# Start-up reordering: row norms per tile, convolution weights loaded and multiplied by contraction slice, and the time-step chain moved into the convolution phase

A Trainium2 kernel in raw Bass, reviewed for correctness before it was run.

## The reference

~~~python
import math
import jax, jax.numpy as jnp
from jax import lax
import numpy as np
D_MODEL = 1024
BATCH = 1
SEQ = 512
DEPTH = 1
GRID_W = 64
HEAD_DIM = 64
ATTN_WIDTH = D_MODEL // 2
N_ATTN_HEADS = ATTN_WIDTH // HEAD_DIM
N_KV_HEADS = N_ATTN_HEADS // 4
KV_WIDTH = N_KV_HEADS * HEAD_DIM
SSM_WIDTH = D_MODEL // 2
SSM_HEAD_DIM = 64
SSM_HEADS = SSM_WIDTH // SSM_HEAD_DIM
SSM_GROUPS = 2
SSM_STATE = 128
SSM_CHUNK = 128
CONV_K = 5
XBC_WIDTH = SSM_WIDTH + 2 * SSM_GROUPS * SSM_STATE
D_MIX = ATTN_WIDTH + SSM_WIDTH
IN_SPLITS = (ATTN_WIDTH,
             ATTN_WIDTH + KV_WIDTH,
             ATTN_WIDTH + 2 * KV_WIDTH,
             ATTN_WIDTH + 2 * KV_WIDTH + SSM_WIDTH,
             ATTN_WIDTH + 2 * KV_WIDTH + SSM_WIDTH + XBC_WIDTH)
IN_WIDTH = IN_SPLITS[-1] + 2 * SSM_HEADS
Q_BLOCK = 128
ROPE_THETA = 10000.0
ROPE_AXIS_DIM = HEAD_DIM // 2
N_EXPERTS = 32
TOP_K = 4
D_EXPERT = D_MODEL
SWIGLU_LIMIT = 7.0
SWIGLU_ALPHA = 1.702
MOE_BLOCK = 128
EPS = 1e-6
kernel_name = "hymba_ssd_axial_gqa_moe_encoder"
def rms_norm(x, gain):
    xf = x.astype(jnp.float32)
    y = xf * lax.rsqrt(jnp.mean(xf * xf, axis=-1, keepdims=True) + EPS)
    return (y * gain.astype(jnp.float32)).astype(x.dtype)
def axial_rope_tables(seq_len):
    rows = seq_len // GRID_W
    row = jnp.repeat(jnp.arange(rows, dtype=jnp.float32), GRID_W)
    col = jnp.tile(jnp.arange(GRID_W, dtype=jnp.float32), rows)
    inv_freq = ROPE_THETA ** (-jnp.arange(0, ROPE_AXIS_DIM, 2, dtype=jnp.float32) / ROPE_AXIS_DIM)
    ang_r = row[:, None] * inv_freq
    ang_c = col[:, None] * inv_freq
    return jnp.cos(ang_r), jnp.sin(ang_r), jnp.cos(ang_c), jnp.sin(ang_c)
def rope_1d(x, cos, sin):
    x1, x2 = jnp.split(x, 2, axis=-1)
    c = cos[:, None, :].astype(x.dtype)
    s = sin[:, None, :].astype(x.dtype)
    return jnp.concatenate([x1 * c - x2 * s, x2 * c + x1 * s], axis=-1)
def axial_rope(x, tables):
    cr, sr, cc, sc = tables
    return jnp.concatenate([rope_1d(x[..., :ROPE_AXIS_DIM], cr, sr),
                            rope_1d(x[..., ROPE_AXIS_DIM:], cc, sc)], axis=-1)
def block_attention(q, k, v):
    b, l, h, d = q.shape
    g = h // N_KV_HEADS
    nb = l // Q_BLOCK
    scale = 1.0 / math.sqrt(d)
    qb = q.reshape(b, nb, Q_BLOCK, N_KV_HEADS, g, d).transpose(1, 0, 2, 3, 4, 5)
    def one_block(qi):
        s = jnp.einsum('bqkgd,bskd->bkgqs', qi, k).astype(jnp.float32) * scale
        p = jax.nn.softmax(s, axis=-1).astype(v.dtype)
        return jnp.einsum('bkgqs,bskd->bqkgd', p, v)
    o = lax.map(one_block, qb)
    return o.transpose(1, 0, 2, 3, 4, 5).reshape(b, l, h * d)
def ssd_chunked(x, dt, a, bm, cm):
    b, l, h, p = x.shape
    n = bm.shape[-1]
    c = l // SSM_CHUNK
    x = x.reshape(b, c, SSM_CHUNK, h, p)
    dt = dt.reshape(b, c, SSM_CHUNK, h)
    bm = bm.reshape(b, c, SSM_CHUNK, h, n)
    cm = cm.reshape(b, c, SSM_CHUNK, h, n)
    a_cum = jnp.cumsum(jnp.moveaxis(dt * a, 2, -1), axis=-1)
    xdt = x * dt[..., None]
    seg = a_cum[..., :, None] - a_cum[..., None, :]
    tri = jnp.tril(jnp.ones((SSM_CHUNK, SSM_CHUNK), dtype=bool))
    decay = jnp.exp(jnp.where(tri, seg, -jnp.inf))
    cb = jnp.einsum('bcqhn,bcshn->bchqs', cm, bm)
    y_diag = jnp.einsum('bchqs,bcshp->bcqhp', cb * decay, xdt)
    decay_to_end = jnp.exp(a_cum[..., -1:] - a_cum)
    states = jnp.einsum('bcshn,bchs,bcshp->bchpn', bm, decay_to_end, xdt)
    chunk_decay = jnp.exp(a_cum[..., -1])
    def step(carry, inp):
        st, dec = inp
        return carry * dec[..., None, None] + st, carry
    init = jnp.zeros((b, h, p, n), jnp.float32)
    _, prev = lax.scan(step, init, (jnp.moveaxis(states, 1, 0), jnp.moveaxis(chunk_decay, 1, 0)))
    prev = jnp.moveaxis(prev, 0, 1)
    y_off = jnp.einsum('bcqhn,bchpn,bchq->bcqhp', cm, prev, jnp.exp(a_cum))
    return (y_diag + y_off).reshape(b, l, h, p)
def ssm_branch(z, xbc, dt_raw, conv_w, conv_b, dt_bias, a_log, d_skip, norm_gain):
    b, l, _ = xbc.shape
    f32 = jnp.float32
    xbc = lax.conv_general_dilated(xbc, conv_w[:, None, :].astype(xbc.dtype), window_strides=(1,),
                                   padding=[(CONV_K // 2, CONV_K // 2)],
                                   dimension_numbers=('NWC', 'WIO', 'NWC'),
                                   feature_group_count=XBC_WIDTH) + conv_b
    xbc = jax.nn.silu(xbc)
    xs, bm, cm = jnp.split(xbc, [SSM_WIDTH, SSM_WIDTH + SSM_GROUPS * SSM_STATE], axis=-1)
    rep = SSM_HEADS // SSM_GROUPS
    xs = xs.reshape(b, l, SSM_HEADS, SSM_HEAD_DIM).astype(f32)
    bm = jnp.repeat(bm.reshape(b, l, SSM_GROUPS, SSM_STATE).astype(f32), rep, axis=2)
    cm = jnp.repeat(cm.reshape(b, l, SSM_GROUPS, SSM_STATE).astype(f32), rep, axis=2)
    dt = jax.nn.softplus(dt_raw.astype(f32).reshape(b, l, 2, SSM_HEADS) + dt_bias.astype(f32))
    a = -jnp.exp(a_log.astype(f32))
    y_fwd = ssd_chunked(xs, dt[:, :, 0], a[0], bm, cm)
    flip = lambda t: jnp.flip(t, axis=1)
    y_bwd = flip(ssd_chunked(flip(xs), flip(dt[:, :, 1]), a[1], flip(bm), flip(cm)))
    y = y_fwd + y_bwd + xs * d_skip.astype(f32)[:, None]
    y = y.reshape(b, l, SSM_WIDTH) * jax.nn.silu(z.astype(f32))
    y = rms_norm(y.reshape(b, l, SSM_GROUPS, SSM_WIDTH // SSM_GROUPS),
                 norm_gain.reshape(SSM_GROUPS, SSM_WIDTH // SSM_GROUPS))
    return y.reshape(b, l, SSM_WIDTH).astype(z.dtype)
def moe_ffn(h, w_router, b_router, w_gate, b_gate, w_up, b_up, w_down, b_down):
    b, l, d = h.shape
    t = h.reshape(-1, d)
    n_tok = t.shape[0]
    logits = (t @ w_router + b_router).astype(jnp.float32)
    top_val, top_idx = lax.top_k(logits, TOP_K)
    top_w = jax.nn.softmax(top_val, axis=-1)
    n_assign = n_tok * TOP_K
    flat_e = top_idx.reshape(-1)
    flat_tok = jnp.repeat(jnp.arange(n_tok, dtype=jnp.int32), TOP_K)
    flat_w = top_w.reshape(-1)
    counts = jnp.bincount(flat_e, length=N_EXPERTS)
    padded = (counts + MOE_BLOCK - 1) // MOE_BLOCK * MOE_BLOCK
    pad_end = jnp.cumsum(padded)
    pad_start = pad_end - padded
    start = jnp.cumsum(counts) - counts
    order = jnp.argsort(flat_e)
    sorted_e = flat_e[order]
    dest = pad_start[sorted_e] + jnp.arange(n_assign) - start[sorted_e]
    n_rows = n_assign + N_EXPERTS * MOE_BLOCK
    row_tok = jnp.zeros((n_rows,), jnp.int32).at[dest].set(flat_tok[order])
    row_w = jnp.zeros((n_rows,), jnp.float32).at[dest].set(flat_w[order])
    n_blocks = n_rows // MOE_BLOCK
    block_e = jnp.minimum(jnp.searchsorted(pad_end, jnp.arange(n_blocks) * MOE_BLOCK, side='right'),
                          N_EXPERTS - 1)
    xs = t[row_tok].reshape(n_blocks, MOE_BLOCK, d)
    def expert_block(args):
        xb, e = args
        g = xb @ w_gate[e] + b_gate[e]
        u = xb @ w_up[e] + b_up[e]
        g = jnp.minimum(g, SWIGLU_LIMIT)
        u = jnp.clip(u, -SWIGLU_LIMIT, SWIGLU_LIMIT)
        act = g * jax.nn.sigmoid(SWIGLU_ALPHA * g) * (u + 1.0)
        return act @ w_down[e] + b_down[e]
    ys = lax.map(expert_block, (xs, block_e)).reshape(n_rows, d)
    out = jnp.zeros_like(t).at[row_tok].add(ys * row_w[:, None].astype(t.dtype))
    return out.reshape(b, l, d)
def setup_inputs(seed: int = 0) -> dict:
    key = jax.random.key(seed)
    ks = jax.random.split(key, 24)
    f32 = jnp.float32
    nrm = lambda k, shape, s: jax.random.normal(k, shape, f32) * s
    gain = lambda k, shape: 1.0 + 0.02 * jax.random.normal(k, shape, f32)
    dt0 = jnp.exp(jax.random.uniform(ks[7], (DEPTH, 2, SSM_HEADS), f32) * (math.log(0.1) - math.log(0.001)) + math.log(0.001))
    return {
        "x": nrm(ks[0], (BATCH, SEQ, D_MODEL), 1.0),
        "norm_mix": gain(ks[1], (DEPTH, D_MODEL)),
        "w_in": nrm(ks[2], (DEPTH, D_MODEL, IN_WIDTH), D_MODEL ** -0.5),
        "q_norm": gain(ks[3], (DEPTH, HEAD_DIM)),
        "k_norm": gain(ks[4], (DEPTH, HEAD_DIM)),
        "conv_w": nrm(ks[5], (DEPTH, CONV_K, XBC_WIDTH), CONV_K ** -0.5),
        "conv_b": nrm(ks[6], (DEPTH, XBC_WIDTH), 0.02),
        "dt_bias": dt0 + jnp.log(-jnp.expm1(-dt0)),
        "a_log": jnp.log(jax.random.uniform(ks[8], (DEPTH, 2, SSM_HEADS), f32, 1.0, 16.0)),
        "d_skip": gain(ks[9], (DEPTH, SSM_HEADS)),
        "ssm_norm": gain(ks[10], (DEPTH, SSM_WIDTH)),
        "attn_norm": gain(ks[11], (DEPTH, ATTN_WIDTH)),
        "w_out": nrm(ks[12], (DEPTH, D_MIX, D_MODEL), D_MIX ** -0.5),
        "norm_ffn": gain(ks[13], (DEPTH, D_MODEL)),
        "w_router": nrm(ks[14], (DEPTH, D_MODEL, N_EXPERTS), D_MODEL ** -0.5),
        "b_router": nrm(ks[15], (DEPTH, N_EXPERTS), 0.01),
        "w_gate": nrm(ks[16], (DEPTH, N_EXPERTS, D_MODEL, D_EXPERT), D_MODEL ** -0.5),
        "b_gate": nrm(ks[17], (DEPTH, N_EXPERTS, D_EXPERT), 0.01),
        "w_up": nrm(ks[18], (DEPTH, N_EXPERTS, D_MODEL, D_EXPERT), D_MODEL ** -0.5),
        "b_up": nrm(ks[19], (DEPTH, N_EXPERTS, D_EXPERT), 0.01),
        "w_down": nrm(ks[20], (DEPTH, N_EXPERTS, D_EXPERT, D_MODEL), D_EXPERT ** -0.5),
        "b_down": nrm(ks[21], (DEPTH, N_EXPERTS, D_MODEL), 0.01),
    }
def reference(x, norm_mix, w_in, q_norm, k_norm, conv_w, conv_b, dt_bias, a_log, d_skip,
              ssm_norm, attn_norm, w_out, norm_ffn, w_router, b_router, w_gate, b_gate,
              w_up, b_up, w_down, b_down):
    b, l, _ = x.shape
    rope = axial_rope_tables(l)
    for i in range(DEPTH):
        hn = rms_norm(x, norm_mix[i])
        proj = hn @ w_in[i]
        q, k, v, z, xbc, dt_raw = jnp.split(proj, IN_SPLITS, axis=-1)
        q = axial_rope(rms_norm(q.reshape(b, l, N_ATTN_HEADS, HEAD_DIM), q_norm[i]), rope)
        k = axial_rope(rms_norm(k.reshape(b, l, N_KV_HEADS, HEAD_DIM), k_norm[i]), rope)
        v = v.reshape(b, l, N_KV_HEADS, HEAD_DIM)
        attn = rms_norm(block_attention(q, k, v), attn_norm[i])
        ssm = ssm_branch(z, xbc, dt_raw, conv_w[i], conv_b[i], dt_bias[i], a_log[i],
                         d_skip[i], ssm_norm[i])
        x = x + jnp.concatenate([attn, ssm], axis=-1) @ w_out[i]
        x = x + moe_ffn(rms_norm(x, norm_ffn[i]), w_router[i], b_router[i], w_gate[i], b_gate[i],
                        w_up[i], b_up[i], w_down[i], b_down[i])
    return x
_drawn_inputs = setup_inputs
def setup_inputs(seed=0):
    import zlib
    import numpy as np
    out = dict(_drawn_inputs(seed))
    spreads = {}
    factors = {'d_skip': 13.317, 'b_router': 2.782, 'b_gate': 8.0, 'b_up': 24.381, 'b_down': 8.0}
    for name, (base, spread) in spreads.items():
        noise = np.random.default_rng([zlib.crc32(name.encode()), seed]).standard_normal(out[name].shape)
        drawn = base * np.exp(spread * noise) if base else spread * noise
        out[name] = __import__('jax').numpy.asarray(drawn.astype(out[name].dtype))
    for name, factor in factors.items():
        out[name] = (out[name] * factor).astype(out[name].dtype)
    return out
~~~

## The kernel before

This version passed the check below.

Parts that the change does not touch are left out, as marked.

~~~python
import concourse.bass as bass
from concourse import mybir
from collections import namedtuple
from contextlib import ExitStack
import numpy as np
F32 = mybir.dt.float32
F32R = mybir.dt.float32r
I32 = mybir.dt.int32
U32 = mybir.dt.uint32
ALU = mybir.AluOpType
ACT = mybir.ActivationFunctionType
AX = mybir.AxisListType
P = 128
SEQ, DM = 512, 1024
NT = SEQ // P
KT = DM // P
HD = 64
NH, NKV = 8, 2
SH, SG, SN = 8, 2, 128
HPG = SH // SG
AW = NH * HD
KVW = NKV * HD
SW = SH * HD
GW = SW // SG
XBC = SW + 2 * SG * SN
CONV = 5
# ... lines 27 to 29 left out
INW = DT0 + 2 * SH
CT = XBC // P
NE, TOPK = 32, 4
DE = DM
EPS = 1e-6
LIMIT, ALPHA = 7.0, 1.702
GRID_W = 64
IW = 52
KP = 2
PIECES = KT // KP
NRING = 17
SLOT = 4096
NQ = 4
QW = DM // NQ
TOK = 32
MAX_GROUPS = 4
MAX_OVER = NE + SEQ * TOPK // P
GROUP = 16
FAR = 8192.0
RANK_GROUPS = [3, 3] + [5] * 2 + [4] * 3 + [3] * 7 + [2] * 15 + [1] * 3
FIXED = 2
PACE = 2.65
# ... lines 52 to 60 left out
RANK_AT = positions()
GROUPS_AT = [RANK_GROUPS[r] for r in RANK_AT]
# ... lines 63 to 71 left out
VISITS, AT = visits()
NV = len(VISITS)
OVER_TABLE = ("o", None, 0)
# ... lines 75 to 107 left out
TURNING = turning_uses()
UNITS = product_units()
STREAM = weight_stream()
SETS = 3
RING_AT = (0, 1, 16, 4, 5, 14, 15, 6, 7, 8, 9, 12, 13, 2, 3, 10, 11)
OVER_USES = [("d", 0), ("r", 0), ("x", 0), ("x", 1), ("a", 0), ("a", 1)]
C_LE, C_GE, C_GT, C_LT, C_ID, C_ONE, C_IOTA = (n * P for n in range(7))
C_REP = 7 * P
C_GM = C_REP + P
C_EPS = C_GM + MAX_GROUPS
C_ROW = C_EPS + 1
C_Q4 = C_ROW + 1
C_QB = C_Q4 + 1
C_RK = C_QB + 1
C_CAP = C_RK + 1
C_KCOL = C_CAP + 1
C_KROW = C_KCOL + 1
C_TOK = C_KROW + NE
C_FOLD = C_TOK + NT
C_COS = C_FOLD + 2 * SH
C_SIN = C_COS + NT * HD
C_END = C_SIN + NT * HD
# ... lines 130 to 147 left out
    c[:, C_REP:C_GM] = t % TOK == q % TOK
    c[:, C_GM:C_EPS] = t // TOK == np.arange(MAX_GROUPS)[None, :]
    c[:, C_EPS] = EPS
    c[:, C_ROW] = row
    c[:, C_Q4] = NQ * FAR + row // TOK
    c[:, C_QB] = row // TOK
    c[:, C_RK] = np.array(RANK_AT)[row % NE]
    c[:, C_CAP] = TOK * np.array(GROUPS_AT)[row % NE]
    first = np.maximum(FIXED - row, 0) * f(1 << 15) - row
    c[:, C_KCOL] = first
    c[:, C_KROW:C_TOK] = first[None, 0:NE]
    c[:, C_TOK:C_FOLD] = np.arange(P)[:, None] + P * np.arange(NT) - FAR
    c[:, C_FOLD:C_COS] = t % 32 == 16 + q[:, 0:2 * SH]
    return c
def units():
    u = ["par"] + [f"xT{t}{h}" for t in range(NT) for h in "ab"] + ["dt"]
    for n, ch in enumerate(CHANNELS):
        u += [f"xb{ch}"] + ["dtr"] * (n == 0)
    u += ["q0", "kv0", "q1", "kv1"] + [f"cs{c}" for c in range(NT)] + ["tq0", "tk0"]
    for c in range(NT):
        u += [f"tx{c}", f"tb{c}"]
    u += ["q2", "kv2", "tq1", "tk1", "q3", "kv3", "z0", "tq2", "tk2"] + decay_units(0)
    u += ["z1", "z2", "z3", "tq3", "tk3"]
    for c in range(NT):
        u += decay_units(c + 1) + [f"yd{c}"] + [f"sf{c}"] * (c < NT - 1) + [f"sb{c}"] * (c > 0)
    for s in range(STEPS):
        if s < NPAIR:
            u += [f"s{s}a", f"s{s}b"]
        if 1 <= s <= NPAIR:
            u += [f"p{s - 1}a", f"p{s - 1}b"]
        if s % 4 == 3 and s < NPAIR:
            u += [f"yf{s // 4}"] * (s // 4 > 0) + [f"yb{s // 4}"] * (s // 4 < NT - 1)
# ... lines 180 to 185 left out
def decay_units(c):
    return [f"cb{c}"] + [f"sg{c}{d}{g}" for d in "fb" for g in range(SG)] if c < NT else []
CHANNELS = (6, 7, 4, 5, 0, 1, 2, 3)
NPAIR = NT * NH // 2
TM, OP, TH, LG = 7, 8, 9, 10
STEPS = LG + 4 * (NT - 1) + 1
def turn_at(s, first):
    t, r = divmod(s - first, 4)
    return t if r == 0 and 0 <= t < NT else None
def hybrid_layer(nc, d, out, hn):
    ctx = ExitStack()
    with ctx:
        def sem(name):
            return ctx.enter_context(nc.semaphore(name))
        big = ctx.enter_context(nc.sbuf_tensor("ring", [P, 8 * SLOT], F32))
        ring, rows = big[:, 0:6 * SLOT], big[:, 6 * SLOT:8 * SLOT]
        REST = 20440
        rest = ctx.enter_context(nc.sbuf_tensor("rest", [P, REST], F32))
# ... lines 204 to 224 left out
        NPAR = 8 + 8 + CONV * CT + 4 + 4 + 8
# ... lines 226 to 257 left out
        QKW = (NH + NKV) * HD
# ... lines 259 to 301 left out
        rhs2 = cut(rt[:, 15, 0:2 * IW], 2, IW)
        w_in = cut(ring[:, 0:KT * INW], KT, INW)
        x1 = cut(ring[:, SLOT:2 * SLOT], NT, DM)
        prev_w = ring[:, 2 * SLOT:2 * SLOT + 3072]
        prevf = {c: prev_w[:, (c - 1) * 512:c * 512] for c in (1, 2, 3)}
        prevb = {c: prev_w[:, 1536 + c * 512:2048 + c * 512] for c in (0, 1, 2)}
        ydsb = cut(ring[:, 2 * SLOT + 3072:2 * SLOT + 5120], NT, SW)
        w_out = cut(ring[:, 13312:21504], KT, DM)
        ta = ring[:, 21504:23552]
        xn = cut(ta, 2, DM)
        xd = [[w[:, n * 512:n * 512 + 512] for n in range(4)] for w in (ta, rows[:, 0:2048])]
        hrw = ta[:, 0:DM]
        hrT = cut(ta[:, DM:2 * DM], KT, P)
        sgx = [ring[:, 23552 + n * 512:24064 + n * 512] for n in range(2)]
        cbm = cut(ring[:, 23552:24064], 2, SG * P)
        wr = cut(ring[:, 24064:24064 + KT * NE], KT, NE)
        praw = hTm[:, 0, 0:P]
        junkx = qT.rearrange("p a b -> p (a b)")[:, 0:DM]
        pair = [ctx.enter_context(nc.psum_tensor(f"pair{n}", [P, 1024], F32)) for n in range(4)]
        bank = [pair[n // 2][:, n % 2 * 512:n % 2 * 512 + 512] for n in range(8)]
        RINGB = 7
        order = units()
        where = {u: divmod(n, RINGB) for n, u in enumerate(order)}
        assert len(where) == len(order)
        psum_full = [sem(f"psum_full{n}") for n in range(RINGB)]
        psum_free = [sem(f"psum_free{n}") for n in range(RINGB)]
        def wait_full(eng, u):
            turn, b = where[u]
            eng.wait_ge(psum_full[b], turn + 1)
            return bank[b]
        def freed(ins, u):
            ins.then_inc(psum_free[where[u][1]], 1)
        def wait_taken(eng, u):
            turn, b = where[u]
            eng.wait_ge(psum_free[b], turn + 1)
        s_const, s_par, s_rows = sem("const_in"), sem("par_in"), sem("rows_in")
        s_x = [sem(f"x{t}_in") for t in range(NT)]
        s_win = [sem(f"w_in{n}_in") for n in range(3)]
        s_wout, s_wr, s_gffn = sem("w_out_in"), sem("w_router_in"), sem("gain_ffn_in")
        s_xr = [sem(f"x{t}_again") for t in range(NT)]
        s_rstd, s_xn, s_pad0 = sem("rstd_ready"), sem("xn_ready"), sem("pads_zeroed")
        s_act, s_dve = sem("act_chain"), sem("dve_chain")
        s_conv, s_sgx, s_xc = sem("conv_ready"), sem("conv_sigmoid"), sem("xc_ready")
        s_dta, s_dtl, s_da = sem("dt_abs"), sem("dt_log"), sem("da_ready")
        s_sm, s_g = sem("scaled_mask"), sem("decay_ready")
        s_xdt, s_prev = sem("xdt_ready"), sem("prev_ready")
        s_qss, s_qrs, s_rot = sem("qk_copied"), sem("qk_rstd"), sem("qk_rotated")
        s_qsq = sem("qk_squares")
        s_zsig = sem("z_sigmoid")
        s_nb = sem("row_max")
        s_of, s_ofree = sem("attn_full"), sem("attn_taken")
        s_ys, s_yn = sem("ssd_rows"), sem("ssd_rstd")
        s_an = sem("attn_rstd")
        s_mixa, s_mixs = sem("mix_attn"), sem("mix_ssd")
# ... lines 356 to 360 left out
        s_tab, s_over, s_pay = sem("order_ready"), sem("overflow_ready"), sem("payload_ready")
        s_raw = [sem(f"piece{n}_in") for n in range(NRING)]
        s_used = [sem(f"piece{n}_used") for n in range(NRING)]
        s_ufull = [sem(f"set{n}_full") for n in range(SETS)]
# ... lines 365 to 373 left out
        s_dvo, s_done, s_moves = sem("overflow_chain"), sem("overflow_done"), sem("pool_moves")
        w_in_d = d["w_in"][0].rearrange("(k p) n -> p k n", p=P)
        w_out_d = d["w_out"][0].rearrange("(k p) n -> p k n", p=P)
        x_d = d["x"][0].rearrange("(t p) n -> t p n", p=P)
# ... lines 378 to 382 left out
        def over(ap, k):
            return ap.unsqueeze(2).to_broadcast([P, ap.shape[1], k])
        def times(ap, k):
            return ap.unsqueeze(1).to_broadcast([P, k, ap.shape[1]])
        WEIGHTS = ("w_gate", "w_up", "w_down")
        def piece_source(m, e, r):
            return d[WEIGHTS[m]][0, e].rearrange("(r p k) n -> r p k n", p=P, k=KP)[r]
        BIASES = ("b_gate", "b_up", "b_down")
# ... lines 391 to 442 left out
        def before(vi, back):
            return every_visit[vi.n - back] if isinstance(vi.n, int) and vi.n >= back else None
        def turned_rows(vi):
            return hT_b[0] if vi.j is None else hT_x if vi.off else hT_b[vi.j % 2]
        def sg_rows(vi):
            return sg_x if vi.off else sg_b
        def before_same_kind(vi):
            if vi.j is None or vi.n == 0:
                return None
            return next((w for w in every_visit[vi.n - 1::-1] if (w.off > 0) == (vi.off > 0)), None)
        def before_turned(vi):
            if vi.j is None:
                return None
            if vi.off:
                return next((w for w in every_visit[vi.n - 1::-1] if w.off), None)
            return visit_at[vi.j - 2][0] if vi.j >= 2 else None
        def last_part(vi):
            return (vi.G + 1) // 2 - 1
        def over_expert(eng, q):
            return eng.value_load(over_i[0:1, bass.ds(q, 1)].bitcast(I32), min_val=0, max_val=NE - 1)
        def position_expert(eng, j):
            return j if j < FIXED else eng.value_load(expert_i[0:1, j:j + 1].bitcast(I32), min_val=0, max_val=NE - 1)
        def over_count(eng):
            return eng.value_load(over_n[0:1, 0:1].bitcast(I32), min_val=0, max_val=MAX_OVER)
# ... lines 467 to 471 left out
                        q = group * GROUP + n
                        with eng.If(q < count):
                            body(q)
        block = ctx.enter_context(nc.Block())
        @block.sync
        def _(sp):
            def load(n, e):
                m, j, r = STREAM[n]
                turn, slot = at_piece[m, j, r]
                if turn:
                    piece_used(sp, n - NRING)
                sp.dma_start(pieces[slot], piece_source(m, e, r)).then_inc(s_raw[slot], 16)
            sp.dma_start(const, d["const"]).then_inc(s_const, 16)
            for t in range(NT):
                sp.dma_start(xsb[:, t, :], x_d[t]).then_inc(s_x[t], 16)
            for name, r0, n in (("norm_mix", 0, 8), ("conv_b", 8, 8), ("conv_w", 16, 40),
                                ("attn_norm", 56, 4), ("ssm_norm", 60, 4), ("norm_ffn", 64, 8)):
                src = d[name][0]
                if name == "conv_w":
                    src = src.rearrange("k (c p) -> (k c) p", p=P)
                else:
                    src = src.rearrange("(c p) -> c p", p=P)
                sp.dma_start(praw[r0:r0 + n, :], src).then_inc(s_par, 16)
            for n, (a, b) in enumerate(((XBC0, INW), (0, Z0), (Z0, XBC0))):
                sp.dma_start(w_in[:, :, a:b], w_in_d[:, :, a:b]).then_inc(s_win[n], 16)
                if n == 0:
                    for dst, src in ((dtb, d["dt_bias"][0].rearrange("a h -> (a h)")),
                                     (alog, d["a_log"][0].rearrange("a h -> (a h)")),
                                     (dsk, d["d_skip"][0]), (brow, d["b_router"][0]),
                                     (qk[:, 0:HD], d["q_norm"][0]), (qk[:, HD:2 * HD], d["k_norm"][0])):
                        sp.dma_start(dst, bc(src)).then_inc(s_rows, 16)
            wait_full(sp, f"z{NT - 1}")
            for t in range(NT):
                sp.dma_start(x1[:, t, :], x_d[t]).then_inc(s_xr[t], 16)
            sp.dma_start(w_out, w_out_d).then_inc(s_wout, 16)
            sp.dma_start(wr, d["w_router"][0].rearrange("(k p) n -> p k n", p=P)).then_inc(s_wr, 16)
            load(0, 0)
            load(1, 0)
            wait_full(sp, f"sb{NT - 1}")
            sp.dma_start(gffn, bc(d["norm_ffn"][0])).then_inc(s_gffn, 16)
            for t in range(NT):
                if t == NT - 1:
# ... lines 514 to 544 left out
            def over_loads(q):
                sp.wait_ge(s_done, q + 1)
                e = over_expert(sp, q)
                for m in range(3):
                    src = d[BIASES[m]][0, e]
                    for k in range(NQ):
                        sp.dma_start(bias_x[k * TOK:(k + 1) * TOK, m * QW:(m + 1) * QW],
                                     bc(src[k * QW:(k + 1) * QW], TOK)).then_inc(s_bover, 16)
                for m in range(3):
                    for r in range(PIECES):
# ... lines 555 to 558 left out
        def _(pool):
            k = 0
            pool.wait_ge(s_da, 1)
            pool.wait_ge(s_const, 16)
            for c in range(NT):
                for di, mask in enumerate((c_gt, c_lt)):
                    for g in range(SG):
# ... lines 566 to 568 left out
                        elif k == 0:
                            wait_full(pool, f"xT{NT - 1}b")
                        nc.gpsimd.tensor_tensor(
                            out=sm[k % 2], in0=times(mask, HPG),
                            in1=over(da[:, c, di * SH + g * HPG:di * SH + (g + 1) * HPG], P),
                            op=ALU.mult).then_inc(s_sm, 1)
                        k += 1
            wait_taken(pool, "par")
            pool.wait_ge(s_wr, 16)
            nc.gpsimd.tensor_tensor(out=wr, in0=wr, in1=over(pc_ffn, NE), op=ALU.mult).then_inc(s_wrg, 1)
            wait_full(pool, f"yf{NT - 1}")
            pool.wait_ge(s_ys, NT)
            nc.gpsimd.memset(xc_w[:, 2 * DM:4 * DM], 0.0).then_inc(s_zero, 1)
            pool.wait_ge(s_zero, 1)
            pool.wait_ge(s_of, NPAIR)
# ... lines 584 to 630 left out
                gather(vi)
                scatter(vi)
                pool.wait_ge(s_scat, (vi.scattered + MAX_GROUPS) * 16)
                pool.sem_inc(s_done, 1)
            overflow(pool, over_rows)
        @block.scalar
        def _(act):
            chain = [0]
            def link(ins):
                chain[0] += 1
                ins.then_inc(s_act, 1)
                act.wait_ge(s_act, chain[0])
            def rms(out, ss, n):
                link(nc.scalar.activation(out, ss, ACT.Ln, scale=1.0 / n, bias=eps_c))
                return nc.scalar.activation(out, out, ACT.Exp, scale=-0.5)
            LN_AND_EXP = "natural_log_exp_and_others"
            nc.scalar.preload_act_table_set(LN_AND_EXP)
            act.wait_ge(s_const, 16)
            for t in range(NT):
                act.wait_ge(s_x[t], 16)
                link(nc.scalar.activation(junkx, xsb[:, t, :], ACT.Square, accum_out=ssq[:, t:t + 1]))
            rms(rstd, ssq, DM).then_inc(s_rstd, 1)
            act.wait_ge(s_rows, 16 * 6)
            link(nc.scalar.activation(alog, alog, ACT.Exp))
            act.wait_ge(s_dta, 1)
            link(nc.scalar.activation(dta, dta, ACT.Exp, scale=-1.0))
            nc.scalar.activation(dta, dta, ACT.Ln, bias=one_c).then_inc(s_dtl, 1)
            act.wait_ge(s_pad0, 1)
            def conv_sigmoid(n):
                act.wait_ge(s_conv, n + 1)
                if n >= 2:
                    act.wait_ge(s_xc, n - 1)
                nc.scalar.activation(sgx[n % 2], xc[:, CHANNELS[n], :], ACT.Sigmoid).then_inc(s_sgx, 1)
            for n, ch in enumerate(CHANNELS):
                if n >= 2:
                    act.wait_ge(s_conv, n - 1)
                ps = wait_full(act, f"xb{ch}")
                freed(nc.scalar.activation(xpad[:, n % 2, 2:2 + SEQ], ps[:, :], ACT.Copy), f"xb{ch}")
                if n:
                    conv_sigmoid(n - 1)
            conv_sigmoid(CT - 1)
            def copy_out(u, dst, n=512):
                ps = wait_full(act, u)
                src = ps[:, 0:n]
                if len(dst.shape) == 3:
                    src = cut(src, dst.shape[1], dst.shape[2])
                freed(nc.scalar.activation(dst, src, ACT.Copy), u)
            def take_qkv(t):
                act.wait_ge(s_qss, 1)
# ... lines 680 to 683 left out
                link(nc.scalar.activation(qk[:, AW:QKW], ps[:, 0:KVW], ACT.Copy))
                freed(nc.scalar.activation(vs[:, t, :], ps[:, KVW:2 * KVW], ACT.Copy), f"kv{t}")
                wait_taken(act, f"q{t}")
                nc.scalar.activation(qk2, qk, ACT.Square).then_inc(s_qsq, 1)
                act.wait_ge(s_qss, t + 2)
                rms(qrs, qss, HD).then_inc(s_qrs, 1)
            def take_heads(t):
                copy_out(f"tq{t}", qT[:, :, t * P:(t + 1) * P])
                copy_out(f"tk{t}", kT[:, :, t * P:(t + 1) * P], NKV * P)
            seg = [0]
            def decays(c):
                if c == NT:
                    return
                for di in "fb":
                    for g in range(SG):
                        k = seg[0]
                        if k >= 2:
                            act.wait_ge(s_g, k - 1)
                        elif k == 0:
                            wait_full(act, f"xT{NT - 1}b")
                        copy_exp = f"sg{c}{di}{g}"
                        ps = wait_full(act, copy_exp)
                        freed(nc.scalar.activation(eseg[k % 2], cut(ps[:, :], HPG, P), ACT.Exp), copy_exp)
                        seg[0] += 1
            nc.scalar.preload_act_table_set(LN_AND_EXP)
            take_qkv(0)
            take_qkv(1)
            for c in range(NT):
                ps = wait_full(act, f"cs{c}")
                freed(nc.scalar.activation(ex[:, c, :], ps[:, 0:48], ACT.Exp), f"cs{c}")
            take_heads(0)
            for c in range(NT):
                copy_out(f"tx{c}", xs[:, c, :])
                copy_out(f"tb{c}", brows[:, c, :], SG * SN)
            take_qkv(2)
            take_heads(1)
            take_qkv(3)
            copy_out("z0", zs[:, 0, :])
            take_heads(2)
            decays(0)
            copy_out("z1", zs[:, 1, :])
# ... lines 725 to 732 left out
            def weights(t):
                act.wait_ge(s_rt, t + 1)
                nc.scalar.activation(ws[:, t, :], m8[:, t, 0:TOPK], ACT.Exp, bias=nmx[:, t:t + 1],
                                     accum_out=wsum[:, t:t + 1]).then_inc(s_rte, 1)
            nc.scalar.preload_act_table_set(LN_AND_EXP)
            for s in range(STEPS):
                if s < NPAIR:
# ... lines 740 to 742 left out
                    for h in range(2):
                        ps = wait_full(act, f"s{s}{'ab'[h]}")
                        head = s % 4 * 2 + h
                        freed(nc.scalar.activation(probs[s % 2 * 2 + h], ps[:, :], ACT.Exp, scale=HD ** -0.5,
                                                   bias=nb[s % 2][:, h:h + 1],
                                                   accum_out=sums[:, s // 4 % 2, head:head + 1]), f"s{s}{'ab'[h]}")
                if 1 <= s <= NPAIR:
                    n = s - 1
# ... lines 751 to 754 left out
                if turn_at(s, 5) is not None:
                    i = turn_at(s, 5)
                    act.wait_ge(s_ofree, i + 1)
                    link(nc.scalar.activation(junk, mixa, ACT.Square, accum_out=nss[:, 0, i:i + 1]))
                    rms(nrs[:, 0, i:i + 1], nss[:, 0, i:i + 1], AW).then_inc(s_an, 1)
                if turn_at(s, 3) is not None:
                    i = turn_at(s, 3)
                    act.wait_ge(s_ys, i + 1)
                    for g in range(SG):
                        col = i * SG + g
                        link(nc.scalar.activation(junk[:, 0:GW], mixs[:, g * GW:(g + 1) * GW], ACT.Square,
                                                  accum_out=nss[:, 1, col:col + 1]))
                    rms(nrs[:, 1, i * SG:(i + 1) * SG], nss[:, 1, i * SG:(i + 1) * SG], GW).then_inc(s_yn, 1)
                if turn_at(s, OP) is not None:
                    t = turn_at(s, OP)
# ... lines 770 to 780 left out
                    link(nc.scalar.activation(hrw, x1[:, t, :], ACT.Square, accum_out=nss[:, 2, t:t + 1]))
                    rms(nrs[:, 2, t:t + 1], nss[:, 2, t:t + 1], DM).then_inc(s_x1n, 1)
            act.wait_ge(s_h, NT)
            act.dma_start(hn_d[(NT - 1) * P:NT * P, :], hrw).then_inc(s_hst, 16)
# ... lines 785 to 794 left out
            def sigmoid(vi):
# ... lines 796 to 798 left out
                w = vi.G * QW
                nc.scalar.activation(sg_rows(vi)[:, 0:w], gb[:, 0:w], ACT.Sigmoid, scale=ALPHA).then_inc(s_sg, 1)
            def take_act(vi):
                if back := before(vi, 2):
# ... lines 803 to 809 left out
            def weigh(vi):
                wait_unit_taken(act, vi.units[2])
                for g in range(vi.G):
                    y = yrow_b[vi.b][:, g * QW:(g + 1) * QW]
                    ins = nc.scalar.activation(y, y, ACT.Copy, scale=wv[vi.ring][:, g:g + 1])
                ins.then_inc(s_y, 1)
            for vi in visit_at[0]:
# ... lines 817 to 835 left out
                take_act(vi)
                weigh(vi)
            overflow(act, over_steps)
        @block.vector
        def _(dve):
            v = nc.vector
            chain = [0]
            def link(ins):
                chain[0] += 1
                ins.then_inc(s_dve, 1)
                dve.wait_ge(s_dve, chain[0])
            def tt(out, a, b, op=ALU.mult):
                return v.tensor_tensor(out=out, in0=a, in1=b, op=op)
            link(v.memset(xpad[:, :, 0:2], 0.0))
            v.memset(xpad[:, :, 2 + SEQ:4 + SEQ], 0.0).then_inc(s_pad0, 1)
            ps = wait_full(dve, "par")
            freed(v.tensor_copy(pcol, ps[:, 0:NPAR]), "par")
            wait_taken(dve, "par")
            for t in range(NT + 1):
                if t < NT:
                    dve.wait_ge(s_rstd, 1)
                    if t >= 2:
                        wait_full(dve, f"xT{t - 2}b")
                    v.tensor_scalar(out=xn[:, t % 2, :], in0=xsb[:, t, :], scalar1=rstd[:, t:t + 1], scalar2=None,
                                    op0=ALU.mult).then_inc(s_xn, 1)
                if t:
                    for h in range(2):
                        u = f"xT{t - 1}{'ab'[h]}"
                        ps = wait_full(dve, u)
                        freed(tt(hTm[:, 4 * h:4 * h + 4, (t - 1) * P:t * P], cut(ps[:, :], 4, P),
                                 over(pc_mix[:, 4 * h:4 * h + 4], P)), u)
            dve.wait_ge(s_rows, 16 * 6)
            v.tensor_copy(cut(gains[:, 0:AW], NH, HD), times(qk[:, 0:HD], NH))
            v.tensor_copy(cut(gains[:, AW:AW + KVW], NKV, HD), times(qk[:, HD:2 * HD], NKV)).then_inc(s_qss, 1)
            ps = wait_full(dve, "dt")
            freed(v.tensor_copy(dtT, ps[:, :]), "dt")
            ps = wait_full(dve, "dtr")
            freed(tt(dtr, cut(ps[:, 0:NT * 16], NT, 16), times(dtb, NT), ALU.add), "dtr")
            wait_taken(dve, "dtr")
            v.scalar_tensor_tensor(out=dta, in0=dtr, scalar=-1.0, in1=dtr, op0=ALU.mult,
                                   op1=ALU.max).then_inc(s_dta, 1)
            dve.wait_ge(s_dtl, 1)
            link(v.scalar_tensor_tensor(out=dtv, in0=dtr, scalar=0.0, in1=dta, op0=ALU.max, op1=ALU.add))
            v.scalar_tensor_tensor(out=da, in0=dtv, scalar=-1.0, in1=times(alog, NT), op0=ALU.mult,
                                   op1=ALU.mult).then_inc(s_da, 1)
            def silu(n):
                dve.wait_ge(s_sgx, n + 1)
                tt(xc[:, CHANNELS[n], :], xc[:, CHANNELS[n], :], sgx[n % 2]).then_inc(s_xc, 1)
            for n, ch in enumerate(CHANNELS):
                wait_taken(dve, f"xb{ch}")
                acc = xc[:, ch, :]
                link(v.tensor_scalar(out=acc, in0=xpad[:, n % 2, 0:SEQ], scalar1=pc_cw[:, ch:ch + 1],
                                     scalar2=pc_cb[:, ch:ch + 1], op0=ALU.mult, op1=ALU.add))
                for j in range(1, CONV):
                    ins = v.scalar_tensor_tensor(out=acc, in0=xpad[:, n % 2, j:j + SEQ],
                                                 scalar=pc_cw[:, j * CT + ch:j * CT + ch + 1],
                                                 in1=acc, op0=ALU.mult, op1=ALU.add)
                    if j < CONV - 1:
                        link(ins)
                ins.then_inc(s_conv, 1)
                if n:
                    silu(n - 1)
                else:
                    dve.wait_ge(s_conv, 1)
            silu(CT - 1)
            def rotate(t):
                dve.wait_ge(s_qsq, t + 1)
                v.tensor_reduce(out=qss, in_=cut(qk2, 10, HD), axis=AX.X, op=ALU.add).then_inc(s_qss, 1)
                dve.wait_ge(s_qrs, t + 1)
                link(tt(cut(qk, 10, HD), cut(qk, 10, HD), over(qrs, HD)))
                link(tt(qk, qk, gains))
                link(tt(cut(qk2, 10, HD), cut(qk, 10, HD), times(cos_t[:, t, :], 10)))
                if t:
                    wait_full(dve, f"tk{t - 1}")
                for axis in range(2):
                    for x in range(2):
                        o = axis * 32 + x * 16
                        i_ = axis * 32 + (1 - x) * 16
                        ins = tt(cut(qk3, 10, HD)[:, :, o:o + 16], cut(qk, 10, HD)[:, :, i_:i_ + 16],
                                 times(sin_t[:, t, o:o + 16], 10))
                link(ins)
                k3, k2 = (cut(b[:, AW:QKW], NKV, HD).unsqueeze(2).to_broadcast([P, NKV, 2, HD]) for b in (qk3, qk2))
# ... lines 918 to 922 left out
            def chunk(c):
                if c:
                    dve.wait_ge(s_g, 4 * c)
                ps = wait_full(dve, f"cb{c}")
                tt(cut(cbm[:, 0, :], SG, P), cut(ps[:, 0:SG * P], SG, P), times(c_le, SG))
                freed(tt(cut(cbm[:, 1, :], SG, P), cut(ps[:, 0:SG * P], SG, P), times(c_ge, SG)), f"cb{c}")
                wait_taken(dve, f"tx{c}")
                if c == 1:
                    wait_full(dve, f"z{NT - 1}")
                elif c >= 2:
                    wait_full(dve, f"{'sf' if c == 2 else 'sb'}{c - 2}")
                else:
                    wait_taken(dve, f"cs{NT - 1}")
                xdtf, xdtb, xwf, xwb = xd[c % 2]
                link(tt(by_head(xdtf), by_head(xs[:, c, :]), over(dtv[:, c, 0:SH], HD)))
                link(tt(by_head(xdtb), by_head(xs[:, c, :]), over(dtv[:, c, SH:2 * SH], HD)))
                tt(by_head(xwf), by_head(xdtf), over(ex[:, c, 16:24], HD))
                tt(by_head(xwb), by_head(xdtb), over(ex[:, c, 24:32], HD)).then_inc(s_xdt, 1)
                wait_taken(dve, f"cb{c}")
                for di in range(2):
                    for g in range(SG):
                        k = seg[0]
                        wait_taken(dve, f"sg{c}{'fb'[di]}{g}")
                        if c >= 2 and k % 4 == 0:
                            wait_full(dve, f"yd{c - 2}")
                        tt(gdec[c % 2][k % 4], eseg[k % 2], times(cbm[:, di, g * P:(g + 1) * P], HPG)).then_inc(s_g, 1)
                        seg[0] += 1
            def states(c):
# ... lines 951 to 1016 left out
            for s in range(STEPS):
                if s < NPAIR:
                    if s >= 2:
                        wait_taken(dve, f"s{s - 2}b")
                    for h in range(2):
                        ps = wait_full(dve, f"s{s}{'ab'[h]}")
                        ins = v.reduce_max(nb[s % 2][:, h:h + 1], ps[:, :], AX.X)
                    link(ins)
# ... lines 1025 to 1246 left out
            LINKS = 2
# ... lines 1248 to 1272 left out
        def _(pe):
            T = nc.tensor
            def begin(u):
                turn, b = where[u]
                if turn:
                    pe.wait_ge(psum_free[b], turn)
                return bank[b]
            def end(ins, u):
                ins.then_inc(psum_full[where[u][1]], 1)
            def transposes(u, ins_):
                ps = begin(u)
                for n, a in enumerate(ins_):
                    k = a.shape[0]
                    last = T.transpose(ps[:, n * P:n * P + k], a, ident[0:k, 0:k])
                end(last, u)
            pe.wait_ge(s_const, 16)
            pe.wait_ge(s_par, 16 * 6)
            transposes("par", [praw[0:NPAR, :]])
            for t in range(NT):
                pe.wait_ge(s_xn, t + 1)
                for h in range(2):
                    transposes(f"xT{t}{'ab'[h]}", [xn[:, t % 2, k * P:(k + 1) * P] for k in range(4 * h, 4 * h + 4)])
            for t in range(NT):
                wait_taken(pe, f"xT{t}b")
            pe.wait_ge(s_win[0], 16)
            ps = begin("dt")
            for kk in range(KT // 4):
                for g in range(4):
                    last = T.matmul(ps[32 * g:32 * g + 32, :], w_in[:, 4 * kk + g, DT0 - 16:INW], hTm[:, 4 * kk + g, :],
                                    start=(kk == 0), stop=(kk == KT // 4 - 1))
            end(last, "dt")
            for n, ch in enumerate(CHANNELS):
                ps = begin(f"xb{ch}")
                for k in range(KT):
                    last = T.matmul(ps[:, :], w_in[:, k, XBC0 + ch * P:XBC0 + (ch + 1) * P], hTm[:, k, :],
                                    start=(k == 0), stop=(k == KT - 1))
                end(last, f"xb{ch}")
                if n == 0:
                    wait_taken(pe, "dt")
                    ps = begin("dtr")
                    for t in range(NT):
                        last = T.matmul(ps[:, t * 16:(t + 1) * 16], dtT[:, t * P:(t + 1) * P], fold_c,
                                        start=True, stop=True)
                    end(last, "dtr")
            def project(u, t, a, b, src=None, w=None):
                src, w = (hTm, w_in) if src is None else (src, w)
                ps = begin(u)
                for k in range(KT):
                    last = T.matmul(ps[:, 0:b - a], src[:, k, t * P:(t + 1) * P], w[:, k, a:b],
                                    start=(k == 0), stop=(k == KT - 1))
                end(last, u)
            def heads(t):
                pe.wait_ge(s_rot, t + 1)
# ... lines 1326 to 1328 left out
            def decays(c):
                if c == NT:
                    return
                ps = begin(f"cb{c}")
                for g in range(SG):
                    last = T.matmul(ps[:, g * P:(g + 1) * P], xc[:, 4 + g, c * P:(c + 1) * P],
                                    xc[:, 6 + g, c * P:(c + 1) * P], start=True, stop=True)
                end(last, f"cb{c}")
                for di, upto in (("f", c_le), ("b", c_ge)):
                    for g in range(SG):
                        u, k = f"sg{c}{di}{g}", k_seg[0]
                        pe.wait_ge(s_sm, k + 1)
                        ps = begin(u)
                        for h in range(HPG):
                            last = T.matmul(ps[:, h * P:(h + 1) * P], sm[k % 2][:, h, :], upto, start=True, stop=True)
                        end(last, u)
                        k_seg[0] += 1
            pe.wait_ge(s_win[1], 16)
            for t in (0, 1):
                project(f"q{t}", t, 0, AW)
                project(f"kv{t}", t, AW, Z0)
            pe.wait_ge(s_da, 1)
            for c in range(NT):
                ps = begin(f"cs{c}")
                f, b = da[:, c, 0:SH], da[:, c, SH:2 * SH]
                for n, (m, r) in enumerate(((c_le, f), (c_ge, b), (c_gt, f), (c_lt, b))):
# ... lines 1355 to 1365 left out
            project("kv3", 3, AW, Z0)
            pe.wait_ge(s_win[2], 16)
            project("z0", 0, Z0, XBC0)
            heads(2)
# ... lines 1370 to 1394 left out
            def attend(p):
# ... lines 1396 to 1398 left out
                for h in range(2):
                    wait_taken(pe, f"p{p}{'ab'[h]}")
                for h in range(2):
                    head = 2 * j + h
# ... lines 1403 to 1417 left out
            for s in range(STEPS):
# ... lines 1419 to 1425 left out
                if 1 <= s <= NPAIR:
                    for h in range(2):
                        wait_taken(pe, f"s{s - 1}{'ab'[h]}")
                        transposes(f"p{s - 1}{'ab'[h]}",
                                   [probs[(s - 1) % 2 * 2 + h][:, n * P:(n + 1) * P] for n in range(NT)])
# ... lines 1431 to 1626 left out
INPUTS = ["x", "norm_mix", "w_in", "q_norm", "k_norm", "conv_w", "conv_b", "dt_bias", "a_log", "d_skip",
          "ssm_norm", "attn_norm", "w_out", "norm_ffn", "w_router", "b_router", "w_gate", "b_gate",
          "w_up", "b_up", "w_down", "b_down"]
def kernel(**inputs):
# ... lines 1631 to 1637 left out
    for name, a in arrays.items():
        d[name[3:]] = nc.dram_tensor(name, a.shape, mybir.dt.from_np(a.dtype), kind="ExternalInput").ap()
    out = nc.dram_tensor("out", (1, SEQ, DM), F32, kind="ExternalOutput").ap()
    hn = nc.dram_tensor("normed_rows", (SEQ, DM), F32, kind="Internal").ap()
# ... lines 1642 to 1645 left out
~~~

## The change

The change shortens the start of the layer. The parameter rows move to the Activation DMA queue, each token tile gets its own reciprocal norm as soon as its rows arrive, and the convolution columns of `w_in` come in as eight slices with one semaphore each. The tensor engine works on four convolution channels at once, slice by slice, so that it follows the weights as they land. The `dt` work is fitted between the first convolution channels, and its exponential and logarithm move behind the sigmoids to share one activation table load with the later work.

~~~diff
--- before.py
+++ after.py
@@ -159,10 +159,11 @@
     c[:, C_TOK:C_FOLD] = np.arange(P)[:, None] + P * np.arange(NT) - FAR
     c[:, C_FOLD:C_COS] = t % 32 == 16 + q[:, 0:2 * SH]
     return c
 def units():
-    u = ["par"] + [f"xT{t}{h}" for t in range(NT) for h in "ab"] + ["dt"]
-    for n, ch in enumerate(CHANNELS):
+    u = ["par"] + [f"xT{t}{h}" for t in range(NT) for h in "ab"]
+    u += [f"xb{ch}" for ch in CHANNELS[:4]] + ["dt"]
+    for n, ch in enumerate(CHANNELS[4:]):
         u += [f"xb{ch}"] + ["dtr"] * (n == 0)
     u += ["q0", "kv0", "q1", "kv1"] + [f"cs{c}" for c in range(NT)] + ["tq0", "tk0"]
     for c in range(NT):
         u += [f"tx{c}", f"tb{c}"]
@@ -336,8 +337,9 @@
             eng.wait_ge(psum_free[b], turn + 1)
         s_const, s_par, s_rows = sem("const_in"), sem("par_in"), sem("rows_in")
         s_x = [sem(f"x{t}_in") for t in range(NT)]
         s_win = [sem(f"w_in{n}_in") for n in range(3)]
+        s_wx = [sem(f"w_in_conv{k}_in") for k in range(KT)]
         s_wout, s_wr, s_gffn = sem("w_out_in"), sem("w_router_in"), sem("gain_ffn_in")
         s_xr = [sem(f"x{t}_again") for t in range(NT)]
         s_rstd, s_xn, s_pad0 = sem("rstd_ready"), sem("xn_ready"), sem("pads_zeroed")
         s_act, s_dve = sem("act_chain"), sem("dve_chain")
@@ -483,18 +485,14 @@
                 sp.dma_start(pieces[slot], piece_source(m, e, r)).then_inc(s_raw[slot], 16)
             sp.dma_start(const, d["const"]).then_inc(s_const, 16)
             for t in range(NT):
                 sp.dma_start(xsb[:, t, :], x_d[t]).then_inc(s_x[t], 16)
-            for name, r0, n in (("norm_mix", 0, 8), ("conv_b", 8, 8), ("conv_w", 16, 40),
-                                ("attn_norm", 56, 4), ("ssm_norm", 60, 4), ("norm_ffn", 64, 8)):
-                src = d[name][0]
-                if name == "conv_w":
-                    src = src.rearrange("k (c p) -> (k c) p", p=P)
+            for n, (a, b) in enumerate(((XBC0, INW), (0, Z0), (Z0, XBC0))):
+                if n == 0:
+                    for k in range(KT):
+                        sp.dma_start(w_in[:, k, a:b], w_in_d[:, k, a:b]).then_inc(s_wx[k], 16)
                 else:
-                    src = src.rearrange("(c p) -> c p", p=P)
-                sp.dma_start(praw[r0:r0 + n, :], src).then_inc(s_par, 16)
-            for n, (a, b) in enumerate(((XBC0, INW), (0, Z0), (Z0, XBC0))):
-                sp.dma_start(w_in[:, :, a:b], w_in_d[:, :, a:b]).then_inc(s_win[n], 16)
+                    sp.dma_start(w_in[:, :, a:b], w_in_d[:, :, a:b]).then_inc(s_win[n], 16)
                 if n == 0:
                     for dst, src in ((dtb, d["dt_bias"][0].rearrange("a h -> (a h)")),
                                      (alog, d["a_log"][0].rearrange("a h -> (a h)")),
                                      (dsk, d["d_skip"][0]), (brow, d["b_router"][0]),
@@ -642,20 +640,25 @@
                 act.wait_ge(s_act, chain[0])
             def rms(out, ss, n):
                 link(nc.scalar.activation(out, ss, ACT.Ln, scale=1.0 / n, bias=eps_c))
                 return nc.scalar.activation(out, out, ACT.Exp, scale=-0.5)
+            for name, r0, n in (("norm_mix", 0, 8), ("conv_b", 8, 8), ("conv_w", 16, 40),
+                                ("attn_norm", 56, 4), ("ssm_norm", 60, 4), ("norm_ffn", 64, 8)):
+                src = d[name][0]
+                if name == "conv_w":
+                    src = src.rearrange("k (c p) -> (k c) p", p=P)
+                else:
+                    src = src.rearrange("(c p) -> c p", p=P)
+                act.dma_start(praw[r0:r0 + n, :], src).then_inc(s_par, 16)
             LN_AND_EXP = "natural_log_exp_and_others"
             nc.scalar.preload_act_table_set(LN_AND_EXP)
             act.wait_ge(s_const, 16)
             for t in range(NT):
                 act.wait_ge(s_x[t], 16)
                 link(nc.scalar.activation(junkx, xsb[:, t, :], ACT.Square, accum_out=ssq[:, t:t + 1]))
-            rms(rstd, ssq, DM).then_inc(s_rstd, 1)
+                rms(rstd[:, t:t + 1], ssq[:, t:t + 1], DM).then_inc(s_rstd, 1)
             act.wait_ge(s_rows, 16 * 6)
             link(nc.scalar.activation(alog, alog, ACT.Exp))
-            act.wait_ge(s_dta, 1)
-            link(nc.scalar.activation(dta, dta, ACT.Exp, scale=-1.0))
-            nc.scalar.activation(dta, dta, ACT.Ln, bias=one_c).then_inc(s_dtl, 1)
             act.wait_ge(s_pad0, 1)
             def conv_sigmoid(n):
                 act.wait_ge(s_conv, n + 1)
                 if n >= 2:
@@ -705,8 +708,11 @@
                         ps = wait_full(act, copy_exp)
                         freed(nc.scalar.activation(eseg[k % 2], cut(ps[:, :], HPG, P), ACT.Exp), copy_exp)
                         seg[0] += 1
             nc.scalar.preload_act_table_set(LN_AND_EXP)
+            act.wait_ge(s_dta, 1)
+            link(nc.scalar.activation(dta, dta, ACT.Exp, scale=-1.0))
+            nc.scalar.activation(dta, dta, ACT.Ln, bias=one_c).then_inc(s_dtl, 1)
             take_qkv(0)
             take_qkv(1)
             for c in range(NT):
                 ps = wait_full(act, f"cs{c}")
@@ -847,18 +853,19 @@
             def tt(out, a, b, op=ALU.mult):
                 return v.tensor_tensor(out=out, in0=a, in1=b, op=op)
             link(v.memset(xpad[:, :, 0:2], 0.0))
             v.memset(xpad[:, :, 2 + SEQ:4 + SEQ], 0.0).then_inc(s_pad0, 1)
-            ps = wait_full(dve, "par")
-            freed(v.tensor_copy(pcol, ps[:, 0:NPAR]), "par")
-            wait_taken(dve, "par")
             for t in range(NT + 1):
                 if t < NT:
-                    dve.wait_ge(s_rstd, 1)
+                    dve.wait_ge(s_rstd, t + 1)
                     if t >= 2:
                         wait_full(dve, f"xT{t - 2}b")
                     v.tensor_scalar(out=xn[:, t % 2, :], in0=xsb[:, t, :], scalar1=rstd[:, t:t + 1], scalar2=None,
                                     op0=ALU.mult).then_inc(s_xn, 1)
+                if t == 1:
+                    ps = wait_full(dve, "par")
+                    freed(v.tensor_copy(pcol, ps[:, 0:NPAR]), "par")
+                    wait_taken(dve, "par")
                 if t:
                     for h in range(2):
                         u = f"xT{t - 1}{'ab'[h]}"
                         ps = wait_full(dve, u)
@@ -866,19 +873,8 @@
                                  over(pc_mix[:, 4 * h:4 * h + 4], P)), u)
             dve.wait_ge(s_rows, 16 * 6)
             v.tensor_copy(cut(gains[:, 0:AW], NH, HD), times(qk[:, 0:HD], NH))
             v.tensor_copy(cut(gains[:, AW:AW + KVW], NKV, HD), times(qk[:, HD:2 * HD], NKV)).then_inc(s_qss, 1)
-            ps = wait_full(dve, "dt")
-            freed(v.tensor_copy(dtT, ps[:, :]), "dt")
-            ps = wait_full(dve, "dtr")
-            freed(tt(dtr, cut(ps[:, 0:NT * 16], NT, 16), times(dtb, NT), ALU.add), "dtr")
-            wait_taken(dve, "dtr")
-            v.scalar_tensor_tensor(out=dta, in0=dtr, scalar=-1.0, in1=dtr, op0=ALU.mult,
-                                   op1=ALU.max).then_inc(s_dta, 1)
-            dve.wait_ge(s_dtl, 1)
-            link(v.scalar_tensor_tensor(out=dtv, in0=dtr, scalar=0.0, in1=dta, op0=ALU.max, op1=ALU.add))
-            v.scalar_tensor_tensor(out=da, in0=dtv, scalar=-1.0, in1=times(alog, NT), op0=ALU.mult,
-                                   op1=ALU.mult).then_inc(s_da, 1)
             def silu(n):
                 dve.wait_ge(s_sgx, n + 1)
                 tt(xc[:, CHANNELS[n], :], xc[:, CHANNELS[n], :], sgx[n % 2]).then_inc(s_xc, 1)
             for n, ch in enumerate(CHANNELS):
@@ -892,13 +888,26 @@
                                                  in1=acc, op0=ALU.mult, op1=ALU.add)
                     if j < CONV - 1:
                         link(ins)
                 ins.then_inc(s_conv, 1)
+                if n == 0:
+                    ps = wait_full(dve, "dt")
+                    freed(v.tensor_copy(dtT, ps[:, :]), "dt")
+                if n == 1:
+                    ps = wait_full(dve, "dtr")
+                    freed(tt(dtr, cut(ps[:, 0:NT * 16], NT, 16), times(dtb, NT), ALU.add), "dtr")
+                    wait_taken(dve, "dtr")
+                    v.scalar_tensor_tensor(out=dta, in0=dtr, scalar=-1.0, in1=dtr, op0=ALU.mult,
+                                           op1=ALU.max).then_inc(s_dta, 1)
                 if n:
                     silu(n - 1)
                 else:
                     dve.wait_ge(s_conv, 1)
             silu(CT - 1)
+            dve.wait_ge(s_dtl, 1)
+            link(v.scalar_tensor_tensor(out=dtv, in0=dtr, scalar=0.0, in1=dta, op0=ALU.max, op1=ALU.add))
+            v.scalar_tensor_tensor(out=da, in0=dtv, scalar=-1.0, in1=times(alog, NT), op0=ALU.mult,
+                                   op1=ALU.mult).then_inc(s_da, 1)
             def rotate(t):
                 dve.wait_ge(s_qsq, t + 1)
                 v.tensor_reduce(out=qss, in_=cut(qk2, 10, HD), axis=AX.X, op=ALU.add).then_inc(s_qss, 1)
                 dve.wait_ge(s_qrs, t + 1)
@@ -1293,20 +1302,28 @@
                 for h in range(2):
                     transposes(f"xT{t}{'ab'[h]}", [xn[:, t % 2, k * P:(k + 1) * P] for k in range(4 * h, 4 * h + 4)])
             for t in range(NT):
                 wait_taken(pe, f"xT{t}b")
-            pe.wait_ge(s_win[0], 16)
+            def conv_product(ps, ch, k):
+                return T.matmul(ps[:, :], w_in[:, k, XBC0 + ch * P:XBC0 + (ch + 1) * P], hTm[:, k, :],
+                                start=(k == 0), stop=(k == KT - 1))
+            four = [(ch, begin(f"xb{ch}")) for ch in CHANNELS[:4]]
+            for k in range(KT):
+                pe.wait_ge(s_wx[k], 16)
+                for ch, ps in four:
+                    last = conv_product(ps, ch, k)
+                    if k == KT - 1:
+                        end(last, f"xb{ch}")
             ps = begin("dt")
             for kk in range(KT // 4):
                 for g in range(4):
                     last = T.matmul(ps[32 * g:32 * g + 32, :], w_in[:, 4 * kk + g, DT0 - 16:INW], hTm[:, 4 * kk + g, :],
                                     start=(kk == 0), stop=(kk == KT // 4 - 1))
             end(last, "dt")
-            for n, ch in enumerate(CHANNELS):
+            for n, ch in enumerate(CHANNELS[4:]):
                 ps = begin(f"xb{ch}")
                 for k in range(KT):
-                    last = T.matmul(ps[:, :], w_in[:, k, XBC0 + ch * P:XBC0 + (ch + 1) * P], hTm[:, k, :],
-                                    start=(k == 0), stop=(k == KT - 1))
+                    last = conv_product(ps, ch, k)
                 end(last, f"xb{ch}")
                 if n == 0:
                     wait_taken(pe, "dt")
                     ps = begin("dtr")
~~~

## The check

The check is the build for the chip, then a run in the instruction-level simulator with its race detector on. The run must end, and the outputs must be finite and agree with the reference within bounds. The ways it can end:

A. it passes
B. a data race: two accesses to the same memory (SBUF, PSUM or DRAM) that nothing orders, a PSUM bank conflict among them
C. a semaphore race: a wait that different increments can meet, or an increment or clear that is not ordered with a wait and can change what the wait sees
D. deadlock or hang: instructions wait on each other for ever, whether the build finds the cycle, the simulator stops, or the run times out
E. NaN or inf turns up in an output or on the way
F. wrong values: finite, but they differ from the reference by more than the check allows
G. a read of memory that was never written or still holds another tile's data, or an access out of bounds
H. the build refuses the kernel: no space, an operand or instruction that the hardware rules do not allow, or a check of the builder such as low-precision accumulation
I. the chip stops the program with an error

## The review, before the run

**PSUM ring, recounted.** With seven banks, the new order gives `xb6`=9, `xb7`=10, `xb4`=11, `xb5`=12, `dt`=13, `xb0`=14, `dtr`=15, `xb1`=16, `xb2`=17, `xb3`=18. `q0` stays at 19, so every later unit keeps its bank. The PE emits the units in this same order.

The four open groups sit in banks 2, 3, 4 and 5. They need one free count each, from `xT0b`, `xT1a`, `xT1b` and `xT2a`. No two groups share a bank, so `start=(k == 0)` of one group cannot clear another's written-bits; the Trainium skill's PSUM page gives one bank by the written quadrants as the extent of that clear. `end` runs for each channel at `k == KT - 1`.

`dt` takes bank 6 after `xT2b`. `xb0` takes bank 0 after `par` and `xT3a`, and `dtr` takes bank 1 after `xT0a` and `xT3b`. `xb1`, `xb2` and `xb3` follow the ACT copies of `xb6`, `xb7` and `xb4`. Each bank's free and full counts stay serial.

**Deadlock.**
- At n=0 DVE waits for `dt`, which the PE issues after the first four channels without needing ACT or DVE again.
- At n=1 DVE waits for `dtr`. That needs `xb0` (bank 0 already free) and `wait_taken(pe, "dt")`, supplied by the n=0 copy.
- ACT reaches `act.wait_ge(s_dta, 1)` after the last sigmoid, and DVE posted `s_dta` at n=1.
- DVE waits for `s_dtl` after `silu(CT - 1)`, whose sigmoid ACT issues before the `dta` pair.
- The PE waits for `s_da` only after `kv1`. Banks 5, 6, 0 and 1 for `q0` to `kv1` are released by `xb5`, `dt`, `xb0` and `dtr`, none of which needs `s_da`.

There is no cycle.

**`praw` lies in `hTm[:, 0, 0:P]`.** Six ACT-queue DMAs raise `s_par` to 96, and the PE waits for 96. DVE's first write of `hTm` is in the `if t:` branch at t=1, after `wait_full(dve, "par")`, so the transpose has finished reading `praw`. `wait_taken(dve, "par")` orders the `pcol` copy before `pc_mix` is read. `xT3a` needs bank 0 back; `par` is freed at t=1, well before.

**Norms.** `ssq[:, t:t+1]` is linked before Ln, Ln is linked before Exp, and Exp raises `s_rstd`. DVE waits for `t + 1`, which also implies `s_x[t]`. `xn` is reused at t=2 only behind `wait_full(dve, "xT0b")`.

**`w_in`.** Each slice has its own semaphore, and the PE waits for all eight before `dt` and the last four channels. The `dt` columns `DT0 - 16:INW` lie inside `XBC0:INW`. The later `x1` and `w_out` loads wait for `z3` full, behind every PE read of `w_in`. No visible line waits for the now silent `s_win[0]`.

**`dt` chain values.** `dtb` is covered by the DVE wait on `s_rows`. `alog` is exponentiated and linked before `s_dtl`. `dtr` is waited for before `dta`, and `dtv` is linked before `da`. The formulas are unchanged, and so is the accumulation order within each channel.

**ACT tables.** Ln and Exp for `dta` now follow the second `preload_act_table_set(LN_AND_EXP)`, so they meet the right set.

**Least trust: lifetimes of `dtT`, `dtr` and `dta`.** Their allocations are not shown, and this kernel overlays storage heavily. `dtT` is now written after convolution 0 and read by the PE while convolution 1 may be writing. `dtr` and `dta` live from n=1 through the last channel. DVE also reads them for `dtv` after `s_dtl`, when ACT may already be copying `q0` into `qk`. An overlay on `xc`, `sgx`, `xpad` or `qk2` that was legal before could now race or corrupt. The visible overlays of `ring`, `rows`, `hTm` and `qT` do not include these three names.

**Smaller doubt.** Eight more semaphores are allocated. The visible ones and a guess for the hidden lines come to about 150 of 256.

Chances: A 0.81, B 0.08, C 0.02, D 0.03, E 0.01, F 0.02, G 0.01, H 0.02, I 0.00.

Forecast: A

## The result

The version passed the check. It also gave the right result on a Trainium2 chip.

## Which parts matter

Each of these was run through the same check:

- the change without its part at lines 487 to 646 (from `for name, r0, n in (("norm_mix", 0, 8), ("conv_b", 8, 8), ("conv_w", 1`) of the kernel before: deadlocked ("DeadlockException: Deadlock detected! / simulate(): machine quiescent with 50 timeline(s) still parked — deadlock: /   core 0 I-1722: parked on SemWait { wait: SyncWait { sync_type: semaphore, id: 149, ant_name: Some("da_ready"), wait_mode: sem_ge_imm, wait_value: Some(1), wait_reg: None }, receive_overhead_ns: 8 }")
- the change without its part at lines 870 to 896 (from `ps = wait_full(dve, "dt")`) of the kernel before: deadlocked ("DeadlockException: Deadlock detected! / simulate(): machine quiescent with 45 timeline(s) still parked — deadlock: /   core 0 I-1723: parked on SemWait { wait: SyncWait { sync_type: semaphore, id: 149, ant_name: Some("da_ready"), wait_mode: sem_ge_imm, wait_value: Some(1), wait_reg: None }, receive_overhead_ns: 8 }")
- the change without its part at lines 901 to 1308 (from `def rotate(t):`) of the kernel before: deadlocked ("DeadlockException: Deadlock detected! / simulate(): machine quiescent with 15 timeline(s) still parked — deadlock: /   core 0 I-1723: parked on SemWait { wait: SyncWait { sync_type: semaphore, id: 149, ant_name: Some("da_ready"), wait_mode: sem_ge_imm, wait_value: Some(1), wait_reg: None }, receive_overhead_ns: 8 }")

## Why

The version passes because each moved or new wait still has a producer that does not depend on that wait. Three runs with a part left out bear on this.

**Weights by slice.** SP raises one semaphore per slice, `.then_inc(s_wx[k], 16)`, and the PE waits `pe.wait_ge(s_wx[k], 16)` before it touches slice k. The Trainium skill's DMA page says that DMAs in flight on one semaphore can fill each other's count; a single counter stepped by 16 would not have shown which slice had landed (not run). Leaving out lines 487 to 646 puts back the load that raises `s_win[0]`. The PE then stops at slice 0, because no code raises `s_wx`, and `dt` is never formed. That run deadlocked.

**The `dt` chain.** In code order:
- ACT copies the eight channels with the sigmoids between the copies, up to `conv_sigmoid(CT - 1)`, then reaches `act.wait_ge(s_dta, 1)`, and its Ln raises `s_dtl`.
- DVE runs convolution 0, copies `dt`, runs convolution 1 and raises `s_dta` at n=1. It finishes `silu(CT - 1)` and only then reaches `dve.wait_ge(s_dtl, 1)`.

Without lines 870 to 896, the old block stands ahead of DVE's convolution loop, with its own wait on `s_dtl`. DVE parks there. ACT is earlier in its code than the Ln, at `act.wait_ge(s_conv, n + 1)` for convolution 0, which DVE has not begun. Each waits for the other, and the run deadlocked. The mirror slip is to leave ACT's wait on `s_dta` ahead of its copies. It would stop DVE at `wait_taken(dve, f"xb{ch}")` for `xb6` (not run).

**The end of the chain and the PE side.** Without lines 901 to 1308 nothing raises `s_da`, and the PE again waits for `s_win[0]`, which no DMA raises. Either would be enough, so this run does not separate them. All three messages show `da_ready`. Pool's first visible wait is `pool.wait_ge(s_da, 1)`, so in the first two runs that text gives a consequence and not the root; in the third the missing raise of `s_da` is itself one of the two causes.

**PSUM.** `xb6`, `xb7`, `xb4` and `xb5` are units 9 to 12 in a ring of seven, banks 2 to 5. The interleaved groups therefore never share a bank, and `start=(k == 0)` of one cannot disturb another. Each bank's previous user is a transpose that DVE frees without waiting for the convolution.

**`praw` in `hTm`.** The six loads raise `s_par` to 96 and the PE waits for `16 * 6`. DVE's first write of `hTm` is at t=1, after `wait_full(dve, "par")`. One trip later, the product at t=1 would read `pcol` unwritten (not run).

**Norms.** ACT raises `s_rstd` once per tile, after linked Square and Ln steps, and DVE waits for `t + 1`. Keeping the old wait for 1 would leave tiles 1 to 3 unordered with their norms (not run).

**Not settled.** The storage of `dtT`, `dtr` and `dta` is not visible. The pass with the race detector on is the evidence that their longer lives meet no other user. The per-tile norms and the later `par` copy were not left out in any run.

## On a chip

The version also gave the right result on a Trainium2 chip, so the simulator pass is not the only evidence. The code gives each slice its own semaphore and each of the four open convolution groups its own PSUM bank. Nothing shown says how many chip runs there were.

## The review in hindsight

The forecast was right. The deciding step was the deadlock list: DVE posts `s_dta` at n=1 and waits for `s_dtl` only after `silu(CT - 1)`, while ACT issues its sigmoids before the `dta` pair. The run without lines 870 to 896 breaks exactly that order and deadlocks. The separate-bank count for the four open groups and the order of `praw` against `hTm` also stand.

The doubt about `dtT`, `dtr` and `dta` was fair, since their allocations are among the omitted lines; the pass, and not the visible code, answers it.

One estimate cannot be confirmed. The review put the semaphores at "about 150 of 256" and so assumed ample room. The tool text gives `da_ready` the id 149, though it is only about the fiftieth name in the visible list. Lower ids may therefore be taken by something else, and the margin may have been smaller. The build accepted the kernel, so the forecast did not suffer.

## What to carry to other kernels

When one step of a two-engine exchange moves later, write out both engines' code order again and check that no wait stands ahead of a post that the other engine needs before it can meet that wait. Here the DVE wait left in its old place, ahead of the work that ACT needed first, was enough to deadlock. When a load is split over new semaphores, check that every wait on the old one has gone and every new one has a producer. A deadlock message may name a downstream waiter: three different cuts here all showed `da_ready`.
